# A change to a kernel

A Trainium2 kernel in raw Bass. Each change is traced through the code before it is run; then its result is given, and at the end why.

## The inputs

From the reference program:

~~~python
D_MODEL = 1024
BATCH = 1
SEQ = 256
DEPTH = 1
CHUNK = 64
RET_HEADS = 4
RET_DK = 128
RET_DV = 256
RET_QK_WIDTH = RET_HEADS * RET_DK
RET_V_WIDTH = RET_HEADS * RET_DV
LRU_WIDTH = 1024
LRU_BLOCKS = 4
LRU_BLOCK = LRU_WIDTH // LRU_BLOCKS
LRU_CONV = 4
LRU_C = 8.0
LRU_MIN_RAD = 0.9
LRU_MAX_RAD = 0.999
D_FF = 3 * D_MODEL
FFN_CONV = 3
ROPE_BASE = 10000.0
RMS_EPS = 1e-6
GN_EPS = 1e-6
IN_SIZES = (RET_QK_WIDTH, RET_QK_WIDTH, RET_V_WIDTH, RET_V_WIDTH,
            LRU_WIDTH, LRU_WIDTH, D_MODEL, D_MODEL)
D_IN = sum(IN_SIZES)
SPLIT_POINTS = tuple(sum(IN_SIZES[:i + 1]) for i in range(len(IN_SIZES) - 1))
DEPTH_2 = 2
D_MIX = D_MODEL
GLA_HEADS = 4
GLA_DV = 64
GLA_DK = GLA_DV // 2
GLA_GATE_RANK = 16
GLA_TAU = 16.0
GLA_CHUNK = 64
CONV_CH = D_MIX // 4
CONV_WIDTH = 31
SWA_Q_HEADS = 8
SWA_KV_HEADS = 2
SWA_HEAD_DIM = 64
SWA_WINDOW = 128
SWA_BLOCK = 128
D_FF_2 = 2816
LN_EPS = 1e-5
_drawn_inputs = setup_inputs
def setup_inputs(seed=0):
    out = dict(first_inputs(seed))
    for name, value in second_inputs(seed + 1).items():
        if name != "x":
            out[name + "_2"] = value
    return out
def setup_inputs(seed=0):
    import zlib
    import numpy as np
    out = dict(_drawn_inputs(seed))
    spreads = {}
    factors = {'merge_gate_b': 8.0,
     'ret_gn_w': 4.042,
     'lru_b_r': 52.164,
     'lru_b_i': 29.375,
     'ffn_conv_b': 2.881,
     'conv_ln_b_2': 3.617,
     'lru_conv_b': 3.187,
     'norm2_w': 2.786}
    for name, (base, spread) in spreads.items():
        noise = np.random.default_rng([zlib.crc32(name.encode()), seed]).standard_normal(out[name].shape)
        drawn = base * np.exp(spread * noise) if base else spread * noise
        out[name] = __import__('jax').numpy.asarray(drawn.astype(out[name].dtype))
    for name, factor in factors.items():
        out[name] = (out[name] * factor).astype(out[name].dtype)
    return out
~~~

## The kernel

This version passes the check below. Parts that the changes do not touch are left out, as marked.

~~~python
from contextlib import ExitStack
import numpy as np
import concourse.bass as bass
from concourse import mybir
F32 = mybir.dt.float32
F32R = mybir.dt.float32r
I32 = mybir.dt.int32
U8 = mybir.dt.uint8
ACT = mybir.ActivationFunctionType
ALU = mybir.AluOpType
AX = mybir.AxisListType.X
P = 128
T = 256
TT = T // P
D = 1024
KT = D // P
UC = 256
FT = UC // P
NS = 3
HEADS, DK, DV, CH = 4, 128, 256, 64
DFF1, DFF2 = 3072, 2816
NF1, NF2 = DFF1 // P, DFF2 // P
DIN2 = 2064
LAYERS = 2
SWH, SWD = 8, 64
GH, GDK, GDV = 4, 32, 64
TAPS = 31
LEV = 8
RMS_EPS = 1e-6
LN_EPS = 1e-5
SQ2PI = 0.7978845608028654
GELU_C = 0.044715
MAGIC = 12582912.0
# ... lines 34 to 39 left out
U1_UP = 42
U1_DOWN = U1_UP + NF1
U1_END = U1_DOWN + 12
UL_DOWN_A = NF2
UL_MIX = NF2 + 12
UL_WOUT = UL_MIX + 9
UL_UP_B = UL_WOUT + 4
UL_DOWN_B = UL_UP_B + NF2
UL = UL_DOWN_B + 12
# ... lines 49 to 54 left out
G1_DOWN = G1_UP + NF1
G1_END = G1_DOWN + 4
GL_DOWN_A = NF2
GL_MIX = NF2 + 4
GL_WOUT = GL_MIX + 9
GL_UP_B = GL_WOUT + 4
GL_DOWN_B = GL_UP_B + NF2
GL = GL_DOWN_B + 4
TOTAL_UNITS = U1_END + LAYERS * UL
QUERY_UNITS = [U1_END + UL * l + UL_MIX + 4 + n for l in range(LAYERS) for n in range(2)]
# ... lines 65 to 70 left out
BANK_MIX, BANK_WOUT, BANK_UP_B = NF2 % 3, (NF2 + 9) % 3, (NF2 + 13) % 3
VCOL = 128
# ... lines 73 to 75 left out
VL = {"norm": 0, "conv_w": 48, "conv_b": 110, "ln_g": 112, "ln_b": 114, "gla_g": 116}
# ... lines 77 to 89 left out
        after = (a[:, None] > mid[None, :]) & (a[:, None] <= a[None, :])
        before = (a[:, None] > a[None, :]) & (a[:, None] <= mid[None, :])
# ... lines 92 to 111 left out
COLS, TABLE, MASKS = tables()
NKEEP = COLS["alibi"][1]
def after(eng, s, n, e=0):
    if not isinstance(e, int):
        eng.wait_ge(s, e + n)
    elif n + e > 0:
        eng.wait_ge(s, n + e)
def build(nc, io, out):
    with ExitStack() as ctx:
        def sb(name, shape, dt=F32, scope=ctx):
            return scope.enter_context(nc.sbuf_tensor(name, shape, dt))
        def sem(name):
            return ctx.enter_context(nc.semaphore(name))
# ... lines 125 to 133 left out
        def const(name):
            return keep[:, COLS[name][0]:COLS[name][1]]
# ... lines 136 to 151 left out
        e2, e3, e4, e5, e6, e7 = (sb(f"e{n}", [P, KT, T], scope=m1) for n in range(2, 8))
# ... lines 153 to 186 left out
        stream = [ctx.enter_context(nc.psum_tensor(f"stream{n}", [P, 512], F32)) for n in range(3)]
        psm = ctx.enter_context(nc.psum_tensor("psm", [P, 4, 512], F32))
        ps7 = ctx.enter_context(nc.psum_tensor("ps7", [P, 512], F32))
        raw_loaded = [sem(f"raw_loaded{s}") for s in range(NS)]
        w_hi_ready, w_split, unit_used = sem("w_hi_ready"), sem("w_split"), sem("unit_used")
# ... lines 192 to 201 left out
        th_ready, h_hi_ready, h_split, tap_ready, conv_done, csq_ready, cube_ready = (sem(n) for n in (
            "th_ready", "h_hi_ready", "h_split", "tap_ready", "conv_done", "csq_ready", "cube_ready"))
# ... lines 204 to 211 left out
        N_SMALL = 7
        def rows(ap, r0=0, n=KT):
            return ap[r0:r0 + n * P, :].rearrange("(k p) n -> p k n", p=P)
        def pair2(bank):
            return bank.rearrange("p (a b) -> p a b", a=2)
        block = ctx.enter_context(nc.Block())
        @block.sync
        def _(sp):
            def fill(c, e, halves):
                s = c % NS
                if not (isinstance(e, int) and c + NS * e < NS):
                    after(sp, w_split, c - NS + 1, e * NS)
                for dst, src in halves(raw[s]):
                    sp.dma_start(dst, src).then_inc(raw_loaded[s], 16)
            def plain(src, n=KT):
                return lambda r: [(r[:, 0:4, :], src[:, 0:4, :]), (r[:, 4:n, :], src[:, 4:n, :])]
            def pair(first, second):
                return lambda r: [(r[:, :, 0:P], first), (r[:, :, P:UC], second)]
            def interleaved(first, second):
                return lambda r: [(r[:, :, SWD * (2 * j + g):SWD * (2 * j + g) + SWD], src[:, :, SWD * j:SWD * j + SWD])
                                  for j in range(2) for g, src in enumerate((first, second))]
# ... lines 233 to 256 left out
            with sp.Fori(0, 2) as i:
                for j in range(6):
                    src = rows(io["ffn_w_down"][0], KT * P * (j % 3))
                    fill(U1_DOWN + j, i * 2, plain(src[:, :, bass.ds(i * 512 + UC * (j // 3), UC)]))
            def ffn(c, l, f):
                g_rows, u_rows = rows(io["ffn_w_gate_2"][l, f]), rows(io["ffn_w_up_2"][l, f])
                fill(c, 0, pair(g_rows[:, :, 0:P], u_rows[:, :, 0:P]))
                with sp.Fori(0, (NF2 - 1) // 3) as i:
                    for j in range(3):
                        at = bass.ds(i * (3 * P) + (j + 1) * P, P)
                        fill(c + 1 + j, i, pair(g_rows[:, :, at], u_rows[:, :, at]))
                with sp.Fori(0, 2) as i:
                    for j in range(6):
                        n = min(KT, NF2 - KT * (j % 3))
                        src = rows(io["ffn_w_down_2"][l, f], KT * P * (j % 3), n)
                        fill(c + NF2 + j, i * 2, plain(src[:, :, bass.ds(i * 512 + UC * (j // 3), UC)], n))
# ... lines 273 to 299 left out
            def power_norm():
                done["norm"] += 1
                pool.wait_ge(var_ready, done["norm"])
                nc.gpsimd.tensor_tensor(rstd2[:, :], var2[:, :], mhalf[:, 0:1].broadcast_to([P, 2]),
                                        ALU.pow).then_inc(rstd_ready, 1)
            def power_heads(n):
                done["head"] += 1
                pool.wait_ge(var8_ready, done["head"])
                nc.gpsimd.tensor_tensor(rstd8[:, 0:n], var8[:, 0:n], mhalf[:, 0:1].broadcast_to([P, n]),
                                        ALU.pow).then_inc(rstd8_ready, 1)
# ... lines 310 to 334 left out
        def _(act):
            count = {"chain": 0, "a_hi": 0, "op_hi": 0}
            third = [0]
            def link(ins):
                count["chain"] += 1
                ins.then_inc(act_chain, 1)
                act.wait_ge(act_chain, count["chain"])
            def hi(c, e=0):
                if isinstance(e, int) and c + NS * e >= TOTAL_UNITS:
                    return
                s = c % NS
                queries = sum(q <= c and q % NS == s for q in QUERY_UNITS)
                after(act, raw_loaded[s], 32 * (c // NS + 1 + queries), e * 32)
                if not (isinstance(e, int) and c + NS * e < NS):
                    after(act, unit_used, c - NS + 1, e * NS)
                nc.scalar.activation(w_hi[s][:, :, :], raw[s][:, :, :], ACT.Copy).then_inc(w_hi_ready, 1)
            def squares(src, tiles=range(KT)):
                for k in tiles:
                    nc.scalar.activation(sq[:, k, :], src[:, k, :], ACT.Square).then_inc(sq_ready, 1)
            def x_squares(n):
                for k in range(KT):
                    act.wait_ge(x_ready, KT * n + k + 1)
                    squares(x, (k,))
            def norm_hi():
                for k in range(KT):
                    count["a_hi"] += 1
                    act.wait_ge(normed, count["a_hi"])
                    nc.scalar.activation(a_hi[:, k, :], hn[:, k, :], ACT.Copy).then_inc(a_hi_ready, 1)
            def operand_hi(dst, src, ready, used=0):
                act.wait_ge(*ready)
                after(act, unit_used, used)
                nc.scalar.activation(dst, src, ACT.Copy).then_inc(op_hi_ready, 1)
            def op(n):
                return op_ready, n
# ... lines 369 to 408 left out
            for n in range(4):
                u = 16 + n
                hi(u + 2)
                act.wait_ge(unit_used, u + 1)
                nc.scalar.activation(g_ret[:, 2 * n:2 * n + 2, :], pair2(stream[u % 3][:, :]), ACT.Tanh,
# ... lines 414 to 416 left out
            for n in range(8):
                if n % 4 == 0:
                    hi(U1_RG + n // 4 + 2)
                g = G1_RG + n
                if n % 4 < 3:
                    act.wait_ge(rg_done, 3 * (n // 4) + n % 4 + 1)
                else:
                    act.wait_ge(unit_used, U1_RG + n // 4 + 1)
                dst = la if n < 4 else i_gate
                for f in range(2):
                    k = 2 * (n % 4) + f
# ... lines 428 to 437 left out
            for n in range(8):
                hi(U1_GATES + n + 2)
                g = G1_GATES + n
                act.wait_ge(unit_used, U1_GATES + n + 1)
                dst = ga if n < 4 else gb
                for f in range(2):
                    k = 2 * (n % 4) + f
# ... lines 445 to 451 left out
            for n in range(8):
                hi(U1_RETO + n + 2)
                if n >= 4:
                    m = n - 4
                    operand_hi(b_hi[:, 2 * m:2 * m + 2, :], ga[:, 2 * m:2 * m + 2, :], op(4 + m), U1_LRUO)
            for n in range(4):
                hi(U1_OUT + n + 2)
                act.wait_ge(group_evac, G1_OUT + n + 1)
                squares(x, (2 * n, 2 * n + 1))
            norm_hi()
            def hidden_hi(j, e3, g0):
                after(act, group_evac, g0 + j + 1, e3)
                dst = h_hi[:, j, :] if isinstance(e3, int) else h_hi[:, bass.ds(e3 + j, 1), :].rearrange("p o n -> p (o n)")
                nc.scalar.activation(dst, hb[:, j % 3, :], ACT.Copy).then_inc(h_hi_ready, 1)
            def ff1_step(j, e, e3):
                def col(name, extra):
                    at = V1B[name] + extra + j
                    return vecs[:, 1, at:at + 1] if isinstance(e3, int) else vecs[:, 1, bass.ds(e3 + at, 1)]
                hi(U1_UP + j + 2, e)
                after(act, unit_used, U1_UP + j + 1, e3)
                nc.scalar.activation(cg[:, j % 3, :], stream[j % 3][:, 0:T], ACT.Identity, bias=col("fconv_b", 0),
                                     scale=col("fconv_w", 2 * NF1)).then_inc(tap_ready, 1)
                if j or not isinstance(e3, int):
                    gelu_tanh(j - 1, e3)
                after(act, conv_done, j + 1, e3)
                nc.scalar.activation(cub[:, j % 3, :], cg[:, j % 3, :], ACT.Square).then_inc(csq_ready, 1)
                if j or not isinstance(e3, int):
                    hidden_hi(j - 1, e3, G1_UP)
            def gelu_tanh(j, e3):
                after(act, cube_ready, j + 1, e3)
                nc.scalar.activation(th[:, j % 3, :], cub[:, j % 3, :], ACT.Tanh, scale=SQ2PI * GELU_C).then_inc(th_ready, 1)
            for j in range(3):
                ff1_step(j, 0, 0)
            with act.Fori(1, NF1 // 3) as i:
                for j in range(3):
                    ff1_step(j, i, i * 3)
            gelu_tanh(NF1 - 1, 0)
            hidden_hi(NF1 - 1, 0, G1_UP)
            for n in range(4):
                for m in range(3):
                    hi(U1_DOWN + 3 * n + m + 2)
                act.wait_ge(group_evac, G1_DOWN + n + 1)
                squares(x, (2 * n, 2 * n + 1))
            def ffn(c0, g0, bank0, h0):
                def unit(j, e, e3):
                    hi(c0 + j + 2, e)
                    after(act, unit_used, c0 + j + 1, e3)
                    nc.scalar.activation(th[:, j % 3, :], stream[(bank0 + j) % 3][:, 0:T], ACT.Tanh,
                                         scale=0.5).then_inc(th_ready, 1)
                    hidden_hi(j, e3, g0)
                unit(0, 0, 0)
                with act.Fori(0, (NF2 - 1) // 3) as i:
                    for j in range(1, 4):
                        unit(j, i, i * 3)
                for n in range(4):
                    for m in range(3):
                        hi(c0 + NF2 + 3 * n + m + 2)
                    act.wait_ge(group_evac, g0 + NF2 + n + 1)
                    squares(hn, (2 * n, 2 * n + 1))
            for l in range(LAYERS):
                c0, g0 = U1_END + UL * l, G1_END + GL * l
                psm0, ps70, op0 = PSM_1 + PSM_L * l, PS7_1 + PS7_L * l, 7 + 2 * l
                x_squares(3 * l)
                norm_hi()
                ffn(c0, g0, 0, 0)
                x_squares(3 * l + 1)
                norm_hi()
                cm, gm = c0 + UL_MIX, g0 + GL_MIX
                hi(cm + 2)
                hi(cm + 3)
                act.wait_ge(ps7_full, ps70 + PS7_Z + 1)
                link(nc.scalar.activation(lg[:, 0, :], ps7[:, 0:T], ACT.Abs))
                nc.scalar.activation(lg[:, 0, :], lg[:, 0, :], ACT.Exp, scale=-1.0).then_inc(ez_ready, 1)
                hi(cm + 4)
                hi(cm + 5)
                act.wait_ge(psm_full, psm0 + PSM_LEV + 1)
                for t in range(TT):
# ... lines 529 to 531 left out
                    ins.then_inc(e_ready, 1)
                hi(cm + 6)
                hi(cm + 7)
                hi(cm + 8)
                hi(cm + 9)
                act.wait_ge(unit_used, cm + 8)
                nc.scalar.activation(th2[:, :, :], pair2(stream[(BANK_MIX + 7) % 3][:, :]), ACT.Tanh,
                                     scale=0.5).then_inc(act2, 1)
                hi(cm + 10)
                act.wait_ge(unit_used, cm + 9)
                nc.scalar.activation(gr[:, :, :], pair2(stream[(BANK_MIX + 8) % 3][:, :]), ACT.Tanh,
# ... lines 543 to 562 left out
                for n in range(4):
                    hi(cm + 11 + n)
                    act.wait_ge(group_evac, g0 + GL_WOUT + n + 1)
                    squares(hn, (2 * n, 2 * n + 1))
                x_squares(3 * l + 2)
                norm_hi()
                ffn(c0 + UL_UP_B, g0 + GL_UP_B, BANK_UP_B, NF2)
        @block.vector
        def _(dve):
            V = nc.vector
            chain = {"n": 0, "e": 0}
            count = {"a_lo": 0, "op_lo": 0}
            def mark(ins):
                chain["n"] += 1
                ins.then_inc(dve_chain, 1)
                return chain["n"]
            def link(ins):
                after(dve, dve_chain, mark(ins), chain["e"])
            def lo(c, e=0):
                if isinstance(e, int) and c + NS * e >= TOTAL_UNITS:
                    return
                s = c % NS
                after(dve, w_hi_ready, c + 1, e * NS)
                V.tensor_tensor(w_lo[s][:, :, :], raw[s][:, :, :], w_hi[s][:, :, :].bitcast(F32),
                                ALU.subtract).then_inc(w_split, 1)
            def operand_lo(dst, src, hi_part):
                count["op_lo"] += 1
                dve.wait_ge(op_hi_ready, count["op_lo"])
                V.tensor_tensor(dst, src, hi_part.bitcast(F32), ALU.subtract).then_inc(op_split, 1)
            def inv_rms(st, p7):
                dve.wait_ge(stat_full, st + 1)
                V.tensor_scalar(var2[:, :], ps7[:, 0:2], RMS_EPS, None, ALU.add).then_inc(var_ready, 1)
                dve.wait_ge(ps7_full, p7 + 1)
                V.tensor_copy(rb[:, :], ps7[:, T:2 * T]).then_inc(ps7_free, 1)
                dve.wait_ge(ps7_free, p7 + 1)
            def pre_norm(st, p7, group, col):
                inv_rms(st, p7)
                def lo_tile(k):
                    count["a_lo"] += 1
                    dve.wait_ge(a_hi_ready, count["a_lo"])
                    V.tensor_tensor(a_lo[:, k, :], hn[:, k, :], a_hi[:, k, :].bitcast(F32),
                                    ALU.subtract).then_inc(a_split, 1)
# ... lines 605 to 611 left out
            def post_norm(st, p7, group, col, scale):
                inv_rms(st, p7)
                at = []
                for k in range(KT + 1):
                    if k < KT:
                        at.append(mark(V.scalar_tensor_tensor(
                            out=hn[:, k, :], in0=hn[:, k, :], scalar=vecs[:, group, col + k:col + k + 1],
                            in1=rb[:, :], op0=ALU.mult, op1=ALU.mult)))
                    if k:
                        dve.wait_ge(dve_chain, at[k - 1])
                        V.scalar_tensor_tensor(out=x[:, k - 1, :], in0=hn[:, k - 1, :], scalar=scale,
                                               in1=x[:, k - 1, :], op0=ALU.mult, op1=ALU.add).then_inc(x_ready, 1)
            def half_log1p(dst, s, s2, e):
                link(V.tensor_scalar(s, e, 2.0, None, ALU.add))
                link(V.reciprocal(s, s))
                link(V.tensor_tensor(s, s, e, ALU.mult))
                link(V.tensor_tensor(s2, s, s, ALU.mult))
                link(V.tensor_scalar(dst, s2, 1.0 / 17, None, ALU.mult))
                for n in (15, 13, 11, 9, 7, 5, 3):
                    link(V.scalar_tensor_tensor(out=dst, in0=dst, scalar=1.0 / n, in1=s2, op0=ALU.add, op1=ALU.mult))
                link(V.scalar_tensor_tensor(out=dst, in0=dst, scalar=1.0, in1=s, op0=ALU.add, op1=ALU.mult))
# ... lines 633 to 678 left out
            def over_tiles(ap):
                return ap.rearrange("p (o n) -> p o n", o=1).broadcast_to([P, KT, T])
# ... lines 681 to 734 left out
            def heads(tile, b):
                return tile[:, 4 * b:4 * b + 4, :].rearrange("p (h d) n -> p h d n", h=2)
            def over_halves(b):
                return psm[:, b, :].rearrange("p (h o n) -> p h o n", h=2, o=1).broadcast_to([P, 2, 2, T])
# ... lines 739 to 781 left out
            for n in range(8):
                lo(U1_GATES + n + 2)
                dve.wait_ge(act_gate, 20 + 2 * n + 2)
                dst = (ga if n < 4 else gb)[:, 2 * (n % 4):2 * (n % 4) + 2, :]
                V.tensor_scalar(dst, dst, 0.5, 0.5, ALU.mult, ALU.add).then_inc(group_evac, 1)
                if n == 0:
# ... lines 788 to 805 left out
            for n in range(4):
                lo(U1_RETO + n + 2)
                if n == 0:
                    operand_lo(a_lo[:, :, :], y_lru[:, :, :], a_hi[:, :, :])
# ... lines 810 to 813 left out
            for n in range(4):
                lo(U1_LRUO + n + 2)
                g = G1_LRUO + n
                dve.wait_ge(unit_used, U1_LRUO + n + 1)
# ... lines 818 to 824 left out
            for n in range(4):
                lo(U1_OUT + n + 2)
                g = G1_OUT + n
                dve.wait_ge(unit_used, U1_OUT + n + 1)
# ... lines 829 to 831 left out
            pre_norm(ST_N1, PS7_N1, 0, V1["norm2"])
            def hidden_lo(j, e3, h0):
                after(dve, h_hi_ready, h0 + j + 1, e3)
                def tile(t):
                    return t[:, j, :] if isinstance(e3, int) else t[:, bass.ds(e3 + j, 1), :].rearrange("p o n -> p (o n)")
                V.tensor_tensor(tile(h_lo), hb[:, j % 3, :], tile(h_hi).bitcast(F32), ALU.subtract).then_inc(h_split, 1)
            def gated(j, e3, th0, val, factor):
                after(dve, th_ready, th0 + j + 1, e3)
                link(V.scalar_tensor_tensor(out=ab[:, j % 3, :], in0=th[:, j % 3, :], scalar=1.0, in1=factor,
                                            op0=ALU.add, op1=ALU.mult))
                V.scalar_tensor_tensor(out=hb[:, j % 3, :], in0=ab[:, j % 3, :], scalar=0.5, in1=val,
                                       op0=ALU.mult, op1=ALU.mult).then_inc(group_evac, 1)
            def ff1_step(j, e, e3):
                def col(tap):
                    at = V1B["fconv_w"] + NF1 * tap + j
                    return vecs[:, 1, at:at + 1] if isinstance(e3, int) else vecs[:, 1, bass.ds(e3 + at, 1)]
                before = j or not isinstance(e3, int)
                lo(U1_UP + j + 2, e)
                after(dve, tap_ready, j + 1, e3)
                bank, c = stream[j % 3], cg[:, j % 3, :]
                link(V.scalar_tensor_tensor(out=c[:, 1:T], in0=bank[:, 0:T - 1], scalar=col(1), in1=c[:, 1:T],
                                            op0=ALU.mult, op1=ALU.add))
                V.scalar_tensor_tensor(out=c[:, 2:T], in0=bank[:, 0:T - 2], scalar=col(0), in1=c[:, 2:T],
                                       op0=ALU.mult, op1=ALU.add).then_inc(conv_done, 1)
                if before:
                    ff1_product(j - 1, e3)
                after(dve, csq_ready, j + 1, e3)
                V.scalar_tensor_tensor(out=cub[:, j % 3, :], in0=cub[:, j % 3, :], scalar=1 / GELU_C, in1=c,
                                       op0=ALU.add, op1=ALU.mult).then_inc(cube_ready, 1)
                if before:
                    hidden_lo(j - 1, e3, 0)
            def ff1_product(j, e3):
                gated(j, e3, 0, stream[j % 3][:, T:2 * T], cg[:, j % 3, :])
            for j in range(3):
                ff1_step(j, 0, 0)
            n0 = chain["n"]
            with dve.Fori(1, NF1 // 3) as i:
                chain["e"] = (i - 1) * 6
                for j in range(3):
                    ff1_step(j, i, i * 3)
                assert chain["n"] - n0 == 6
            chain["n"], chain["e"] = n0 + 6 * (NF1 // 3 - 1), 0
            ff1_product(NF1 - 1, 0)
            hidden_lo(NF1 - 1, 0, 0)
            for n in range(4):
                for m in range(3):
                    lo(U1_DOWN + 3 * n + m + 2)
                dve.wait_ge(unit_used, U1_DOWN + 3 * n + 3)
                dst = x[:, 2 * n:2 * n + 2, :]
                V.tensor_tensor(dst, dst, pair2(psm[:, n % 2, :]), ALU.add).then_inc(group_evac, 1)
            dve.wait_ge(group_evac, G1_END)
            inv_rms(ST_NF, PS7_NF)
            for k in range(KT):
                V.scalar_tensor_tensor(out=x[:, k, :], in0=x[:, k, :], scalar=vecs[:, 0, V1["norm_f"] + k:V1["norm_f"] + k + 1],
                                       in1=rb[:, :], op0=ALU.mult, op1=ALU.mult).then_inc(x_ready, 1)
            def ffn(c0, g0, bank0, h0):
                def unit(j, e, e3):
                    lo(c0 + j + 2, e)
                    bank = stream[(bank0 + j) % 3]
                    gated(j, e3, h0, bank[:, T:2 * T], bank[:, 0:T])
                    hidden_lo(j, e3, h0)
                unit(0, 0, 0)
                n0 = chain["n"]
                with dve.Fori(0, (NF2 - 1) // 3) as i:
                    chain["e"] = i * 3
                    for j in range(1, 4):
                        unit(j, i, i * 3)
                    assert chain["n"] - n0 == 3
                chain["n"], chain["e"] = n0 + 3 * ((NF2 - 1) // 3), 0
                for n in range(4):
                    for m in range(3):
                        lo(c0 + NF2 + 3 * n + m + 2)
                    dve.wait_ge(unit_used, c0 + NF2 + 3 * n + 3)
                    V.tensor_copy(hn[:, 2 * n:2 * n + 2, :], pair2(psm[:, n % 2, :])).then_inc(group_evac, 1)
                dve.wait_ge(group_evac, g0 + NF2 + 4)
            for l in range(LAYERS):
                c0, g0 = U1_END + UL * l, G1_END + GL * l
                psm0, ps70, st0, h0 = PSM_1 + PSM_L * l, PS7_1 + PS7_L * l, ST_1 + ST_L * l, NF1 + 2 * NF2 * l
                group = 2 + l
                def vec(name, k):
                    return vecs[:, group, VL[name] + k:VL[name] + k + 1]
                dve.wait_ge(x_ready, KT * (3 * l + 1))
                pre_norm(st0 + ST_G0, ps70 + PS7_G0, group, 0)
                ffn(c0, g0, 0, h0)
                post_norm(st0 + ST_G1, ps70 + PS7_G1, group, 8, 0.5)
                dve.wait_ge(x_ready, KT * (3 * l + 2))
                pre_norm(st0 + ST_G2, ps70 + PS7_G2, group, 16)
                cm, gm = c0 + UL_MIX, g0 + GL_MIX
                def bank(n):
                    return stream[(BANK_MIX + n) % 3]
                def gla_scores(n):
                    dve.wait_ge(psm_full, psm0 + PSM_GLA + n + 1)
                    dve.wait_ge(zeroed, 2 * l + 1)
                    for m in range(4):
                        mask = masks[:, 4 * (n % 2) + m:4 * (n % 2) + m + 1, :].broadcast_to([P, GH, P])
                        ins = V.copy_predicated(s_gla[:, n // 2, :, :], mask, psm[:, :, m * P:m * P + P])
                        if m < 3:
                            link(ins)
                    ins.then_inc(psm_free, 1)
                    dve.wait_ge(psm_free, psm0 + PSM_GLA + n + 1)
                lo(cm + 2)
                dve.wait_ge(unit_used, cm + 1)
                V.tensor_copy(glr_t[0:16, :], bank(0)[0:16, 0:T]).then_inc(group_evac, 1)
                lo(cm + 3)
                dve.wait_ge(unit_used, cm + 2)
                V.tensor_scalar(qg[:, :], bank(1)[:, 0:T], GDK ** -0.5, None, ALU.mult)
# ... lines 938 to 942 left out
                V.scalar_tensor_tensor(out=lg[:, 1, :], in0=lg[:, 4, :], scalar=-2.0, in1=lg[:, 1, :],
                                       op0=ALU.mult, op1=ALU.add).then_inc(glog_ready, 1)
                lo(cm + 4)
                dve.wait_ge(unit_used, cm + 3)
                V.tensor_copy(vg[:, :, :], pair2(bank(2)[:, :])).then_inc(group_evac, 1)
                lo(cm + 5)
                dve.wait_ge(unit_used, cm + 4)
                V.tensor_copy(ks[:, :], bank(3)[:, 0:T])
# ... lines 951 to 957 left out
                for n in range(2):
                    lo(cm + 6 + n)
                    dve.wait_ge(unit_used, cm + 5 + n)
                    V.tensor_scalar(qs[:, 2 * n:2 * n + 2, :], pair2(bank(4 + n)[:, :]), SWD ** -0.5, None,
                                    ALU.mult).then_inc(group_evac, 1)
                    gla_scores(n)
                lo(cm + 8)
                dve.wait_ge(unit_used, cm + 7)
                V.tensor_scalar(ca[:, :, :], pair2(bank(6)[:, :]), 0.5, None, ALU.mult).then_inc(group_evac, 1)
# ... lines 967 to 992 left out
                def per_row(n, a, width):
                    return mx[:, n, a:a + 8].rearrange("p (h o) -> p h o", o=1).broadcast_to([P, SWH, width])
# ... lines 995 to 1033 left out
                def over_tiles2(ap):
                    return ap.rearrange("p (o n) -> p o n", o=1).broadcast_to([P, 2, T])
# ... lines 1036 to 1059 left out
                for n in range(4):
                    lo(cm + 11 + n)
                    dve.wait_ge(unit_used, cm + 10 + n)
                    V.tensor_copy(hn[:, 2 * n:2 * n + 2, :],
                                  pair2(stream[(BANK_WOUT + n) % 3][:, :])).then_inc(group_evac, 1)
                dve.wait_ge(group_evac, g0 + GL_WOUT + 4)
                post_norm(st0 + ST_G3, ps70 + PS7_G3, group, 24, 1.0)
                dve.wait_ge(x_ready, KT * (3 * l + 3))
# ... lines 1068 to 1075 left out
        def _(pe):
            seen = {"sq": 0, "pow": 0}
            def mm(dst, lhs, rhs, start, stop):
                return nc.tensor.matmul(dst, lhs, rhs, start=start, stop=stop, skip_group_check=True)
            def split_unit(c, e=0):
                after(pe, w_split, c + 1, e * NS)
            def feature_major(s, dst, tiles, hi_t, lo_t, first, last, kts=range(KT), ready=None):
                for n, (lhs, at) in enumerate(tiles):
                    for k in kts:
                        if ready and n == 0:
                            ready(k)
                        to = dst[:, at:at + T]
                        begin, end = first and n == 0 and k == kts[0], last and n == len(tiles) - 1 and k == kts[-1]
                        mm(to, lhs(w_hi[s], k), hi_t[:, k, :], begin, False)
                        mm(to, lhs(w_hi[s], k), lo_t[:, k, :], False, False)
                        ins = mm(to, lhs(w_lo[s], k), hi_t[:, k, :], False, end)
                return ins
            def block_cols(f):
                return lambda w, k: w[:, k, f * P:f * P + P]
            BOTH = [(block_cols(0), 0), (block_cols(1), T)]
            def token_major(s, dst, col, width, at, begin):
                for t in range(TT):
                    to = dst[:, at + t * width:at + t * width + width]
                    tok = slice(t * P, t * P + P)
                    for k in range(KT):
                        w = slice(col, col + width)
                        mm(to, a_hi[:, k, tok], w_hi[s][:, k, w], begin and t == 0 and k == 0, False)
                        mm(to, a_lo[:, k, tok], w_hi[s][:, k, w], False, False)
                        ins = mm(to, a_hi[:, k, tok], w_lo[s][:, k, w], False, t == TT - 1 and k == KT - 1)
                return ins
            def bank_free(g, e3=0, back=2):
                after(pe, group_evac, g - back, e3)
            def a_ready(n):
                return lambda k: pe.wait_ge(a_split, KT * n + k + 1)
            def norm(st, p7):
                after(pe, ps7_free, p7)
                for k in range(KT):
                    seen["sq"] += 1
                    pe.wait_ge(sq_ready, seen["sq"])
                    for t in range(TT):
                        ins = mm(ps7[:, t:t + 1], sq[:, k, t * P:t * P + P], means[:, 0:1], k == 0 and t == 0,
                                 k == KT - 1 and t == TT - 1)
                ins.then_inc(stat_full, 1)
                seen["pow"] += 1
                pe.wait_ge(rstd_ready, seen["pow"])
                for t in range(TT):
                    ins = mm(ps7[:, T + t * P:T + t * P + P], rstd2[:, t:t + 1].broadcast_to([P, P]), ident, t == 0, t == 1)
                ins.then_inc(ps7_full, 1)
# ... lines 1124 to 1139 left out
            def project(c, g, bank, hi_t, lo_t, ready=None):
                split_unit(c)
                bank_free(g)
                feature_major(c % NS, bank, BOTH[0:1], hi_t, lo_t, True, False, ready=ready)
                ins = feature_major(c % NS, bank, BOTH[1:2], hi_t, lo_t, False, True)
                ins.then_inc(unit_used, 1)
# ... lines 1146 to 1152 left out
            for u in range(8, 20):
# ... lines 1154 to 1170 left out
                if u in (13, 16):
                    pe.wait_ge(psm_free, PSM_O + 1)
                    if u == 16:
                        pe.wait_ge(o_sq, 1)
                    src = o_ret if u == 13 else sq
                    after(pe, ps7_free, PS7_N1)
                    for t in range(TT):
# ... lines 1178 to 1182 left out
                if u in (15, 17):
                    if u == 15:
                        pe.wait_ge(mean_ready, 1)
                    else:
                        pe.wait_ge(rstd8_ready, 1)
                    pe.wait_ge(psm_free, PSM_MEAN if u == 15 else PSM_VAR)
                    src = var8 if u == 15 else rstd8
                    for h in range(HEADS):
                        for t in range(TT):
# ... lines 1192 to 1196 left out
            for m in range(2):
                c = U1_RG + m
                split_unit(c)
                for n in range(4):
                    g = G1_RG + 4 * m + n
                    bank_free(g)
                    ins = feature_major(c % NS, stream[g % 3], BOTH, b_hi, b_lo, True, True, kts=(2 * n, 2 * n + 1))
                    if n < 3:
                        ins.then_inc(rg_done, 1)
# ... lines 1206 to 1214 left out
            for n in range(4):
                project(U1_OUT + n, G1_OUT + n, stream[(G1_OUT + n) % 3], b_hi, b_lo,
                        (lambda k: pe.wait_ge(op_split, 4 + k // 2)) if n == 0 else None)
            norm(ST_N1, PS7_N1)
            def hidden(c, e, g, e3, bank, ready=None):
                split_unit(c, e)
                bank_free(g, e3)
                feature_major(c % NS, bank, BOTH[0:1], a_hi, a_lo, True, False, ready=ready)
                ins = feature_major(c % NS, bank, BOTH[1:2], a_hi, a_lo, False, True)
                ins.then_inc(unit_used, 1)
            def down(c, g, nf):
                with pe.Fori(0, 2) as i:
                    for j in range(6):
                        n, m = j // 3, j % 3
                        split_unit(c + j, i * 2)
                        if m == 0:
                            bank_free(g + n, i * 2, back=1)
                        k0 = KT * m
                        kts = range(min(KT, nf - k0))
                        hi_t, lo_t = h_hi[:, k0:k0 + len(kts), :], h_lo[:, k0:k0 + len(kts), :]
                        ins = feature_major((c + j) % NS, psm[:, n, :], BOTH, hi_t, lo_t, m == 0, m == 2, kts=kts)
                        ins.then_inc(unit_used, 1)
            for j in range(3):
                hidden(U1_UP + j, 0, G1_UP + j, 0, stream[j % 3], a_ready(1) if j == 0 else None)
            with pe.Fori(1, NF1 // 3) as i:
                for j in range(3):
                    hidden(U1_UP + j, i, G1_UP + j, i * 3, stream[j % 3])
            pe.wait_ge(h_split, NF1)
            down(U1_DOWN, G1_DOWN, NF1)
            norm(ST_NF, PS7_NF)
            def ffn(c, g, bank0, norm_no, h_done):
                hidden(c, 0, g, 0, stream[bank0], a_ready(norm_no))
                with pe.Fori(0, (NF2 - 1) // 3) as i:
                    for j in range(1, 4):
                        hidden(c + j, i, g + j, i * 3, stream[(bank0 + j) % 3])
                pe.wait_ge(h_split, h_done)
                down(c + NF2, g + NF2, NF2)
            for l in range(LAYERS):
                c0, g0 = U1_END + UL * l, G1_END + GL * l
                psm0, ps70, st0 = PSM_1 + PSM_L * l, PS7_1 + PS7_L * l, ST_1 + ST_L * l
                norm(st0 + ST_G0, ps70 + PS7_G0)
                ffn(c0, g0, 0, 2 + 3 * l, NF1 + NF2 * (2 * l + 1))
                norm(st0 + ST_G1, ps70 + PS7_G1)
                norm(st0 + ST_G2, ps70 + PS7_G2)
                cm, gm = c0 + UL_MIX, g0 + GL_MIX
                def bank(n):
                    return stream[(BANK_MIX + n) % 3]
                def psm_ready(n):
                    pe.wait_ge(psm_free, psm0 + n)
                def cols(tile, n):
                    return tile[:, n * P:n * P + P]
# ... lines 1266 to 1290 left out
                def head(tile, h):
                    return tile[GDK * h:GDK * h + GDK]
                def gla_scores(n):
# ... lines 1294 to 1296 left out
                    for m in range(4):
                        level = 4 * (n % 2) + m
                        for h in range(GH):
                            if level < LEV - 1:
                                k_t, q_t = head(ek[:, 1, t, level, :], h), head(qe[:, t, level, :], h)
                            else:
                                k_t, q_t = head(cols(kg, t), h), head(cols(qg, t), h)
                            ins = mm(psm[:, h, m * P:m * P + P], k_t, q_t, m == 0, m == 3)
# ... lines 1305 to 1318 left out
                def window_scores(b):
                    psm_ready(PSM_SWA + b)
                    for n in range(4):
                        half, j = n % 2, 2 * b + n // 2
                        part = slice(SWD * half, SWD * half + SWD)
                        mm(psm[:, n, 0:T], qs[part, j, P:T], ks[part, :], True, False)
                        ins = mm(psm[:, n, T:384], qs[part, j, 0:P], ks[part, 0:P], False, True)
                    ins.then_inc(psm_full, 1)
# ... lines 1327 to 1372 left out
                for n in range(2):
                    pe.wait_ge(ps7_free, ps70 + PS7_CMEAN + n)
                    if n == 0:
                        pe.wait_ge(yc_ready, l + 1)
                    else:
                        pe.wait_ge(yc_sq, l + 1)
                    src = yc[0] if n == 0 else sq2
                    for t in range(TT):
                        for f in range(2):
                            ins = mm(ps7[:, t:t + 1], cols(src[:, f, :], t), means[:, 1:2], t + f == 0, t + f == 2)
                    ins.then_inc(stat_full, 1)
                    if n == 0:
                        pe.wait_ge(mean_ready, l + 2)
                    else:
                        pe.wait_ge(rstd8_ready, 2 * l + 3)
                    per = var8 if n == 0 else rstd8
                    for t in range(TT):
                        ins = mm(ps7[:, T + t * P:T + t * P + P], per[:, t:t + 1].broadcast_to([P, P]), ident, t == 0, t == 1)
                    ins.then_inc(ps7_full, 1)
                pe.wait_ge(op_split, 7 + 3 * l + 3)
                for n in range(4):
                    project(cm + 9 + n, g0 + GL_WOUT + n, stream[(BANK_WOUT + n) % 3], b_hi, b_lo)
                norm(st0 + ST_G3, ps70 + PS7_G3)
                norm(st0 + ST_G4, ps70 + PS7_G4)
                ffn(c0 + UL_UP_B, g0 + GL_UP_B, BANK_UP_B, 4 + 3 * l, NF1 + NF2 * (2 * l + 2))
                norm(st0 + ST_G5, ps70 + PS7_G5)
            pe.wait_ge(x_ready, KT * (3 * LAYERS + 1))
            pe.wait_ge(psm_free, PSM_1 + PSM_L * LAYERS)
            for t in range(TT):
                for k in range(KT):
                    n = KT * t + k
                    ins = nc.tensor.transpose(psm[:, n // 4, (n % 4) * P:(n % 4) * P + P], x[:, k, t * P:t * P + P], ident)
            ins.then_inc(psm_full, 1)
def kernel(**inputs):
    import concourse.bacc as bacc
    from concourse.bass_utils import run_bass_kernel_spmd as run
    def rows(name, *index):
        return np.asarray(inputs[name])[index].reshape(-1, P)
    vec_rows = np.zeros((P, 4, VCOL), np.float32)
    for name, src in (("norm1", "norm1_w"), ("gate_b", "merge_gate_b"), ("gn", "ret_gn_w"), ("lconv_w", "lru_conv_w"),
                      ("lconv_b", "lru_conv_b"), ("b_r", "lru_b_r"), ("b_i", "lru_b_i"), ("lam", "lru_lambda"),
                      ("norm2", "norm2_w"), ("norm_f", "norm_f_w")):
        r = rows(src)
        vec_rows[V1[name]:V1[name] + len(r), 0] = r
    for name, src in (("fconv_w", "ffn_conv_w"), ("fconv_b", "ffn_conv_b")):
        r = rows(src)
        vec_rows[V1B[name]:V1B[name] + len(r), 1] = r
    for l in range(LAYERS):
        for name, src in (("norm", "norm_g_2"), ("conv_w", "conv_w_2"), ("conv_b", "conv_b_2"), ("ln_g", "conv_ln_g_2"),
                          ("ln_b", "conv_ln_b_2"), ("gla_g", "gla_norm_g_2")):
            r = rows(src, l)
            vec_rows[VL[name]:VL[name] + len(r), 2 + l] = r
    gate2 = np.concatenate([np.asarray(inputs["gla_w_gate2_2"]), np.asarray(inputs["gla_b_gate_2"])[:, None]], axis=1)
    sink = np.asarray(inputs["swa_sinks_2"]).reshape(LAYERS, 2, 2, 2).transpose(0, 2, 3, 1).reshape(LAYERS, 1, 8)
# ... lines 1427 to 1435 left out
    io = {name: nc.dram_tensor(f"in_{name}", a.shape, mybir.dt.from_np(a.dtype), kind="ExternalInput").ap()
          for name, a in sent.items()}
    out = nc.dram_tensor("out", (1, T, D), F32, kind="ExternalOutput").ap()
# ... lines 1439 to 1442 left out
~~~

## The check

Each version is built for the chip and then run in the instruction-level simulator with its race detector on. The run must end, and the outputs must be finite and agree with the reference within bounds. A version can fail by a data race, a semaphore race, a deadlock, NaN or inf, wrong values, a read of memory that it has not written, or a refusal by the build. The simulator fills memory that was never written with NaN and refuses most reads of bytes that still belong to an earlier tile.

## Change 1, to the kernel above

~~~diff
--- before.py
+++ after.py
@@ -467,19 +467,21 @@
                 def col(name, extra):
                     at = V1B[name] + extra + j
                     return vecs[:, 1, at:at + 1] if isinstance(e3, int) else vecs[:, 1, bass.ds(e3 + at, 1)]
-                hi(U1_UP + j + 2, e)
                 after(act, unit_used, U1_UP + j + 1, e3)
                 nc.scalar.activation(cg[:, j % 3, :], stream[j % 3][:, 0:T], ACT.Identity, bias=col("fconv_b", 0),
                                      scale=col("fconv_w", 2 * NF1)).then_inc(tap_ready, 1)
-                if j or not isinstance(e3, int):
+                before = j or not isinstance(e3, int)
+                if before:
                     gelu_tanh(j - 1, e3)
+                hi(U1_UP + j + 3, e)
                 after(act, conv_done, j + 1, e3)
                 nc.scalar.activation(cub[:, j % 3, :], cg[:, j % 3, :], ACT.Square).then_inc(csq_ready, 1)
-                if j or not isinstance(e3, int):
+                if before:
                     hidden_hi(j - 1, e3, G1_UP)
             def gelu_tanh(j, e3):
                 after(act, cube_ready, j + 1, e3)
                 nc.scalar.activation(th[:, j % 3, :], cub[:, j % 3, :], ACT.Tanh, scale=SQ2PI * GELU_C).then_inc(th_ready, 1)
+            hi(U1_UP + 2)
             for j in range(3):
                 ff1_step(j, 0, 0)
             with act.Fori(1, NF1 // 3) as i:
@@ -488,21 +490,23 @@
             gelu_tanh(NF1 - 1, 0)
             hidden_hi(NF1 - 1, 0, G1_UP)
             for n in range(4):
-                for m in range(3):
-                    hi(U1_DOWN + 3 * n + m + 2)
+                for m in range(3 if n < 3 else 2):
+                    hi(U1_DOWN + 3 * n + m + 3)
                 act.wait_ge(group_evac, G1_DOWN + n + 1)
                 squares(x, (2 * n, 2 * n + 1))
             def ffn(c0, g0, bank0, h0):
                 def unit(j, e, e3):
                     hi(c0 + j + 2, e)
+                    if j or not isinstance(e3, int):
+                        hidden_hi(j - 1, e3, g0)
                     after(act, unit_used, c0 + j + 1, e3)
                     nc.scalar.activation(th[:, j % 3, :], stream[(bank0 + j) % 3][:, 0:T], ACT.Tanh,
                                          scale=0.5).then_inc(th_ready, 1)
-                    hidden_hi(j, e3, g0)
                 unit(0, 0, 0)
                 with act.Fori(0, (NF2 - 1) // 3) as i:
                     for j in range(1, 4):
                         unit(j, i, i * 3)
+                hidden_hi(NF2 - 1, 0, g0)
                 for n in range(4):
                     for m in range(3):
                         hi(c0 + NF2 + 3 * n + m + 2)
@@ -846,7 +850,6 @@
                     at = V1B["fconv_w"] + NF1 * tap + j
                     return vecs[:, 1, at:at + 1] if isinstance(e3, int) else vecs[:, 1, bass.ds(e3 + at, 1)]
                 before = j or not isinstance(e3, int)
-                lo(U1_UP + j + 2, e)
                 after(dve, tap_ready, j + 1, e3)
                 bank, c = stream[j % 3], cg[:, j % 3, :]
                 link(V.scalar_tensor_tensor(out=c[:, 1:T], in0=bank[:, 0:T - 1], scalar=col(1), in1=c[:, 1:T],
@@ -855,13 +858,15 @@
                                        op0=ALU.mult, op1=ALU.add).then_inc(conv_done, 1)
                 if before:
                     ff1_product(j - 1, e3)
+                if j > 1 or not isinstance(e3, int):
+                    hidden_lo(j - 2, e3, 0)
+                lo(U1_UP + j + 3, e)
                 after(dve, csq_ready, j + 1, e3)
                 V.scalar_tensor_tensor(out=cub[:, j % 3, :], in0=cub[:, j % 3, :], scalar=1 / GELU_C, in1=c,
                                        op0=ALU.add, op1=ALU.mult).then_inc(cube_ready, 1)
-                if before:
-                    hidden_lo(j - 1, e3, 0)
             def ff1_product(j, e3):
                 gated(j, e3, 0, stream[j % 3][:, T:2 * T], cg[:, j % 3, :])
+            lo(U1_UP + 2)
             for j in range(3):
                 ff1_step(j, 0, 0)
             n0 = chain["n"]
@@ -872,10 +877,11 @@
                 assert chain["n"] - n0 == 6
             chain["n"], chain["e"] = n0 + 6 * (NF1 // 3 - 1), 0
             ff1_product(NF1 - 1, 0)
+            hidden_lo(NF1 - 2, 0, 0)
             hidden_lo(NF1 - 1, 0, 0)
             for n in range(4):
-                for m in range(3):
-                    lo(U1_DOWN + 3 * n + m + 2)
+                for m in range(3 if n < 3 else 2):
+                    lo(U1_DOWN + 3 * n + m + 3)
                 dve.wait_ge(unit_used, U1_DOWN + 3 * n + 3)
                 dst = x[:, 2 * n:2 * n + 2, :]
                 V.tensor_tensor(dst, dst, pair2(psm[:, n % 2, :]), ALU.add).then_inc(group_evac, 1)
@@ -889,7 +895,8 @@
                     lo(c0 + j + 2, e)
                     bank = stream[(bank0 + j) % 3]
                     gated(j, e3, h0, bank[:, T:2 * T], bank[:, 0:T])
-                    hidden_lo(j, e3, h0)
+                    if j or not isinstance(e3, int):
+                        hidden_lo(j - 1, e3, h0)
                 unit(0, 0, 0)
                 n0 = chain["n"]
                 with dve.Fori(0, (NF2 - 1) // 3) as i:
@@ -898,6 +905,7 @@
                         unit(j, i, i * 3)
                     assert chain["n"] - n0 == 3
                 chain["n"], chain["e"] = n0 + 3 * ((NF2 - 1) // 3), 0
+                hidden_lo(NF2 - 1, 0, h0)
                 for n in range(4):
                     for m in range(3):
                         lo(c0 + NF2 + 3 * n + m + 2)
@@ -1222,7 +1230,7 @@
                 feature_major(c % NS, bank, BOTH[0:1], a_hi, a_lo, True, False, ready=ready)
                 ins = feature_major(c % NS, bank, BOTH[1:2], a_hi, a_lo, False, True)
                 ins.then_inc(unit_used, 1)
-            def down(c, g, nf):
+            def down(c, g, nf, h0):
                 with pe.Fori(0, 2) as i:
                     for j in range(6):
                         n, m = j // 3, j % 3
@@ -1231,6 +1239,7 @@
                             bank_free(g + n, i * 2, back=1)
                         k0 = KT * m
                         kts = range(min(KT, nf - k0))
+                        pe.wait_ge(h_split, h0 + k0 + len(kts))
                         hi_t, lo_t = h_hi[:, k0:k0 + len(kts), :], h_lo[:, k0:k0 + len(kts), :]
                         ins = feature_major((c + j) % NS, psm[:, n, :], BOTH, hi_t, lo_t, m == 0, m == 2, kts=kts)
                         ins.then_inc(unit_used, 1)
@@ -1239,21 +1248,19 @@
             with pe.Fori(1, NF1 // 3) as i:
                 for j in range(3):
                     hidden(U1_UP + j, i, G1_UP + j, i * 3, stream[j % 3])
-            pe.wait_ge(h_split, NF1)
-            down(U1_DOWN, G1_DOWN, NF1)
+            down(U1_DOWN, G1_DOWN, NF1, 0)
             norm(ST_NF, PS7_NF)
-            def ffn(c, g, bank0, norm_no, h_done):
+            def ffn(c, g, bank0, norm_no, h0):
                 hidden(c, 0, g, 0, stream[bank0], a_ready(norm_no))
                 with pe.Fori(0, (NF2 - 1) // 3) as i:
                     for j in range(1, 4):
                         hidden(c + j, i, g + j, i * 3, stream[(bank0 + j) % 3])
-                pe.wait_ge(h_split, h_done)
-                down(c + NF2, g + NF2, NF2)
+                down(c + NF2, g + NF2, NF2, h0)
             for l in range(LAYERS):
                 c0, g0 = U1_END + UL * l, G1_END + GL * l
                 psm0, ps70, st0 = PSM_1 + PSM_L * l, PS7_1 + PS7_L * l, ST_1 + ST_L * l
                 norm(st0 + ST_G0, ps70 + PS7_G0)
-                ffn(c0, g0, 0, 2 + 3 * l, NF1 + NF2 * (2 * l + 1))
+                ffn(c0, g0, 0, 2 + 3 * l, NF1 + NF2 * (2 * l))
                 norm(st0 + ST_G1, ps70 + PS7_G1)
                 norm(st0 + ST_G2, ps70 + PS7_G2)
                 cm, gm = c0 + UL_MIX, g0 + GL_MIX
@@ -1394,7 +1401,7 @@
                     project(cm + 9 + n, g0 + GL_WOUT + n, stream[(BANK_WOUT + n) % 3], b_hi, b_lo)
                 norm(st0 + ST_G3, ps70 + PS7_G3)
                 norm(st0 + ST_G4, ps70 + PS7_G4)
-                ffn(c0 + UL_UP_B, g0 + GL_UP_B, BANK_UP_B, 4 + 3 * l, NF1 + NF2 * (2 * l + 2))
+                ffn(c0 + UL_UP_B, g0 + GL_UP_B, BANK_UP_B, 4 + 3 * l, NF1 + NF2 * (2 * l + 1))
                 norm(st0 + ST_G5, ps70 + PS7_G5)
             pe.wait_ge(x_ready, KT * (3 * LAYERS + 1))
             pe.wait_ge(psm_free, PSM_1 + PSM_L * LAYERS)
~~~

### Trace

1. The hunks, in order.
   - ACT `ff1_step`: `hi` moves after `gelu_tanh(j-1)` and its unit goes from `U1_UP+j+2` to `+3`. `hi(U1_UP+2)` is issued once before the loop. Touches `w_hi`, `raw_loaded`, `unit_used`.
   - ACT first down section: `hi` units become `U1_DOWN+3n+m+3`, with two of them at n=3.
   - ACT `ffn`: `hidden_hi` is delayed by one unit, with a tail call for `NF2-1`. Touches `h_hi`, `hb`, `th`, `group_evac`.
   - DVE `ff1_step`: `lo` moves to `+3`, and `hidden_lo(j-1)` becomes `hidden_lo(j-2)`, placed before `lo`. An extra tail `hidden_lo(NF1-2)` is added, and the down section's `lo` is renumbered.
   - DVE `ffn`: `hidden_lo` is delayed by one unit, with a tail.
   - PE `down`: gains `h0` and a per-unit `pe.wait_ge(h_split, h0 + k0 + len(kts))`. The full `h_split` waits are removed and the callers' arguments change.

2. Is every weight unit split exactly once, in order? U1_UP=42, NF1=24, U1_DOWN=66, U1_END=78. The section for `U1_OUT` (38..41) ends with `hi(43)`. Then come `hi(44)` explicitly, 45..47 from the three Python steps, and c=45+j+3i for i=1..7, whose last is 68. The down section gives 69,70,71; 72,73,74; 75,76,77; then 78,79. `ffn` unit 0 continues with c0+2=80. DVE's `lo` follows the same sequence. `w_hi_ready` and `w_split` keep equalling the unit index plus one.

3. Are the waits inside `hi(U1_UP+j+3, e)` right? For c=45, slot 0: `raw_loaded[0]` must reach 32·(15+1)+32e. With i=1 the unit is 48, 48//3+1=17, which agrees. No query unit lies at or below 79, so `queries` is 0. `unit_used` must reach c-2=43+3i, which is U1_UP+j+1 for that step, already awaited before the tap. PE has therefore finished the unit that held the slot. PE had waited for its `w_split`, so the earlier `lo` read of that `w_hi` is also over. `lo` writes `w_lo` after `w_hi_ready`, behind the same wait. No overwrite is left open.

4. Can the raw fill stall this? `fill(c)` waits `w_split` c-2, meaning `lo(c-3)`. For c=42+j+3 that is `lo(42+j)`, done in DVE step j-3 or before the loop. It is already past.

5. Does the reordered `ff1` loop deadlock? Take middle step j=10.
   - ACT: tap(10) after `unit_used` 53; tanh(9) after `cube_ready` 10, which DVE step 9 ends with; `hi(55)`; `conv_done` 11; Square(10); `hidden_hi(9)` after `group_evac` G1_UP+10.
   - DVE: conv(10) after `tap_ready` 11; product(9) after `th_ready` 10; `hidden_lo(8)` after `h_hi_ready` 9; `lo(55)`; `csq_ready` 11; cube(10).
   - `hidden_hi(8)` ended ACT step 9 and needs product(8) from DVE step 9, which precedes that step's `csq_ready` wait. `lo(55)` follows `hi(55)`, which needs no DVE step-10 result. product(9) comes before `lo(55)`, so `hidden_hi(9)` is satisfiable. PE unit 11 needs `lo(53)`, from DVE step 8. Each arrow points to an earlier item.

6. Do the shifted indices hold at the first trips? At j=0 and 1 no `hidden_lo` is issued, at j=2 `hidden_lo(0)`. In the loop with i=1, j=0 it gets -2: `h_hi_ready` waits 3-1=2, the tile is `bass.ds(3-2,1)` = 1, and `hb[:, -2 % 3]` is slot 1. All name unit 1. At i=7, j=2 it is unit 21; the tail handles 22 and 23. All 24 tiles get a low part. Links remain two per step, so the `== 6` assertion holds.

7. Could `hb` be overwritten before its delayed read? product(9) writes slot 0 in step 10; the former owner is unit 6. `hidden_lo(6)` was issued in step 8, and step 9's `hidden_lo(7)` waited `h_hi_ready` 8, so ACT's read of unit 6 was complete. The DVE read itself precedes the write on the same queue, which the Trainium skill's PSUM page calls strict FIFO. That alone orders issue, so it needs its own look: between `hidden_lo(6)` and product(9) DVE passes the links of steps 9 and 10, waiting on completions of later DVE instructions on that in-order datapath. In the tail, product(23) writes slot 2 while `hidden_lo(22)` reads slot 1. The read of fresh data is ordered through `group_evac`, ACT, then `h_hi_ready`.

8. `cg`, `cub` and `th`? tap(j) rewrites unit j-3's slot after PE's `bank_free` required product(j-3), which follows cube(j-3). tanh(j) in step j+1 follows `hidden_hi(j-1)`, hence product(j-1), so th's reader j-3 is finished. Square(j) follows tanh(j-3), whose completion led to the `group_evac` ACT already awaited.

9. The `ffn` delay: unit j on ACT does `hi`, `hidden_hi(j-1)`, tanh(j); DVE does `lo`, gated(j), `hidden_lo(j-1)`. gated(j-1) needs only tanh(j-1), so `hidden_hi(j-1)` can be met before tanh(j). First loop trip: i=0, j=1 handles unit 0 with `group_evac` g0+1. Last: i=6, j=3 handles unit 20; the tail handles 21 in slot 0. gated(j) writes the slot of j-3; DVE had awaited `h_hi_ready` h0+j-1 in unit j-1, covering ACT's read. `th[j%3]` is rewritten after product(j-1). Three links per trip remain.

10. Is the early start of `down` safe? Waits are h0+8, h0+16, then h0+24 for NF1 or h0+22 for NF2. With h0 = 0, 24+44l and 24+44l+22, each group's maximum equals the old full wait. `h_split` is raised only by DVE in tile order, after `h_hi_ready`, so both halves of the named tiles exist.

11. What else did the removed wait protect? psm bank 0 in the first group: `bank_free(..., back=1)` still requires `group_evac` G1_DOWN-1, so products 0..22 are done, well after DVE's earlier psm work; group 1 asks for all products. Remaining product work reads stream banks, not psm. Tail progress: ACT and DVE finish `hidden_hi` and `hidden_lo` before `hi(69)` waits `unit_used` 67, so PE unit 2 (h_split 24) gets its input. `hi(71)` waits `unit_used` 69, served by units 66..68, whose splits precede it. n=3's `hi(79)` waits 77, served by c=76, split at n=2.

12. Could next-FFN `h_hi` writes meet PE reads of the last `down`? `hidden_hi(0)` follows `unit_used` of the next hidden unit, which PE issues after that `down`; matmuls complete in program order per the Trainium skill's TensorE page.

13. Weighing: `gla_scores` and `pre_norm` are partly unseen but untouched. No fault was met. The riskiest new access is PE reading `h_hi`/`h_lo` while later tiles are still being written; `pe.wait_ge(h_split, h0 + k0 + len(kts))` closes it. The forecast is a pass.

Verdict before the run: it passes the check (chance of passing: 91 in 100).

### Result

The version passed the check.

## Why change 1 passed

A near version failed with a data race:

~~~text
RaceCondition: Single-core race (core 0)
READ(raw2) without proper synchronization with prior op WRITE(raw2) that updates raw_loaded2 to 880, but this READ only waited on raw_loaded2 >= 864. The prior op is SDMA packets on HWDGE queue of SP (qSPDynamicHW) engines 0,1,2,3,4,5,6,7,8,9,10,11,12,13,14,15 (#167 on engine 0).
[cut]
~~~

From that version to this one:

~~~diff
--- before.py
+++ after.py
@@ -491,5 +491,5 @@
             hidden_hi(NF1 - 1, 0, G1_UP)
             for n in range(4):
-                for m in range(3):
+                for m in range(3 if n < 3 else 2):
                     hi(U1_DOWN + 3 * n + m + 3)
                 act.wait_ge(group_evac, G1_DOWN + n + 1)
@@ -881,5 +881,5 @@
             hidden_lo(NF1 - 1, 0, 0)
             for n in range(4):
-                for m in range(3):
+                for m in range(3 if n < 3 else 2):
                     lo(U1_DOWN + 3 * n + m + 3)
                 dve.wait_ge(unit_used, U1_DOWN + 3 * n + 3)
~~~

The change runs `hi` and `lo` one unit further ahead during the first FFN, so the most fragile place is the seam where the next `ffn` takes over. With U1_DOWN = 42 + 24 = 66 and U1_END = 66 + 12 = 78, `hi(U1_DOWN + 3 * n + m + 3)` yields 69..77 for n = 0..2. At n = 3, `range(3 if n < 3 else 2)` yields only 78 and 79. The next `ffn` starts with `hi(c0 + j + 2, e)`, unit 80, so each unit is split once.

The near version kept `range(3)`, which also issued unit 80 at n = 3, so `ffn` split it a second time. Unit 80 uses slot 2 and waits 32·(80//3 + 1) = 864. The first `lo(80)` raises `w_split` to 81, exactly what `fill` awaits for unit 83 (83 − 3 + 1), again slot 2. The first DMA of that fill takes `raw_loaded2` from 864 to 880, the message's numbers. The racing read is likely the second `hi(80)`; the message names neither its engine nor its line, and a second `lo(80)` reads the same buffer.

The rule comes from the code: `w_split` licenses the refill, so no later read of that unit may follow. The message confirms it.

The trace in hindsight. The forecast was right. Step 2 decided it: its list ends "then 78,79" and `ffn` "continues with c0+2=80", the seam that the near version broke. Step 4 adds the refill rule, `w_split` c−2. Step 13 ranked the early `down` reads as riskiest; that place also holds, through the per-unit `h_split` wait. Step 2's U1_OUT range of 38..41 and step 11's "DVE's earlier psm work" rest on left-out lines. The pass settles, for the simulator, the open doubts about deadlock in the reordered loops and about reuse of `hb` and `h_hi`; the chip was not run.

To carry over. When a software pipeline's prefetch distance changes in one section, list the unit numbers across the seam into the next section and check that each is issued exactly once, because a repeated unit reads a slot whose refill its first split already allowed.
